# A change to a kernel

A Trainium2 kernel in raw Bass for eight cores. Each change is traced through the code before it is run; then its result is given, and at the end why.

## The inputs

From the reference program:

~~~python
D_MODEL = 1024
BATCH = 1
SEQ = 512
DEPTH = 1
MEM_LEN = 256
MLA_HEADS = 8
MLA_NOPE_DIM = 64
MLA_ROPE_DIM = 32
MLA_V_DIM = 64
MLA_Q_LORA = 384
MLA_KV_LORA = 256
FOX_HEADS = 8
FOX_HEAD_DIM = 64
MEM_HEADS = 4
MEM_HEAD_DIM = 128
N_BRANCHES = 3
D_FF = 2816
BLOCK_Q = 128
ROPE_THETA = 10000.0
LN_EPS = 1e-5
RMS_EPS = 1e-6
DEEPNORM_ALPHA = (2.0 * DEPTH) ** 0.25
DEEPNORM_BETA = (8.0 * DEPTH) ** -0.25
MLA_W = MLA_HEADS * MLA_V_DIM
FOX_W = FOX_HEADS * FOX_HEAD_DIM
MEM_W = MEM_HEADS * MEM_HEAD_DIM
IN_COLS = MLA_Q_LORA + MLA_KV_LORA + MLA_ROPE_DIM + 3 * FOX_W + FOX_HEADS + MEM_W + N_BRANCHES * D_MODEL
kernel_name = "hybrid_mla_fox_memxattn_macaron_deepnorm"
_drawn_inputs = setup_inputs
def setup_inputs(seed: int = 0) -> dict:
    key = jax.random.key(seed)
    ks = jax.random.split(key, 32)
    L = DEPTH
    def nrm(k, shape, scale):
        return jax.random.normal(k, shape, jnp.float32) * scale
    x = nrm(ks[0], (BATCH, SEQ, D_MODEL), 1.0)
    mem = nrm(ks[1], (BATCH, MEM_LEN, D_MODEL), 1.0)
    start = jax.random.randint(ks[2], (BATCH, 1), 0, 1024, dtype=jnp.int32)
    positions = (start + jnp.arange(SEQ, dtype=jnp.int32)[None, :]).astype(jnp.int32)
    return {
        "x": x,
        "mem": mem,
        "positions": positions,
        "ln1_g": 1.0 + nrm(ks[3], (L, D_MODEL), 0.02),
        "ln1_b": nrm(ks[4], (L, D_MODEL), 0.02),
        "ffn1_w_in": nrm(ks[5], (L, D_MODEL, 2 * D_FF), D_MODEL ** -0.5),
        "ffn1_w_down": nrm(ks[6], (L, D_FF, D_MODEL), D_FF ** -0.5 * DEEPNORM_BETA),
        "w_in": nrm(ks[7], (L, D_MODEL, IN_COLS), D_MODEL ** -0.5),
        "b_gate": nrm(ks[8], (L, N_BRANCHES * D_MODEL), 0.01),
        "mla_q_norm": 1.0 + nrm(ks[9], (L, MLA_Q_LORA), 0.02),
        "mla_w_uq": nrm(ks[10], (L, MLA_Q_LORA, MLA_HEADS * (MLA_NOPE_DIM + MLA_ROPE_DIM)), MLA_Q_LORA ** -0.5),
        "mla_kv_norm": 1.0 + nrm(ks[11], (L, MLA_KV_LORA), 0.02),
        "mla_w_ukv": nrm(ks[12], (L, MLA_KV_LORA, MLA_HEADS * (MLA_NOPE_DIM + MLA_V_DIM)), MLA_KV_LORA ** -0.5),
        "fox_b_f": 2.0 + nrm(ks[13], (L, FOX_HEADS), 0.5),
        "mem_w_kv": nrm(ks[14], (L, D_MODEL, 2 * MEM_W), D_MODEL ** -0.5),
        "w_br_mla": nrm(ks[15], (L, MLA_W, D_MODEL), MLA_W ** -0.5),
        "w_br_fox": nrm(ks[16], (L, FOX_W, D_MODEL), FOX_W ** -0.5),
        "w_br_mem": nrm(ks[17], (L, MEM_W, D_MODEL), MEM_W ** -0.5),
        "w_out": nrm(ks[18], (L, D_MODEL, D_MODEL), D_MODEL ** -0.5 * DEEPNORM_BETA),
        "ln2_g": 1.0 + nrm(ks[19], (L, D_MODEL), 0.02),
        "ln2_b": nrm(ks[20], (L, D_MODEL), 0.02),
        "ffn2_w_in": nrm(ks[21], (L, D_MODEL, 2 * D_FF), D_MODEL ** -0.5),
        "ffn2_w_down": nrm(ks[22], (L, D_FF, D_MODEL), D_FF ** -0.5 * DEEPNORM_BETA),
        "ln3_g": 1.0 + nrm(ks[23], (L, D_MODEL), 0.02),
        "ln3_b": nrm(ks[24], (L, D_MODEL), 0.02),
    }
def setup_inputs(seed=0):
    import zlib
    import numpy as np
    out = dict(_drawn_inputs(seed))
    spreads = {}
    factors = {'ln1_g': 2.942,
     'b_gate': 34.779,
     'mla_q_norm': 8.0,
     'mla_kv_norm': 8.0,
     'fox_b_f': 3.046,
     'ln2_g': 2.806,
     'ln2_b': 2.919,
     'ln3_g': 8.443,
     'ln3_b': 8.278}
    for name, (base, spread) in spreads.items():
        noise = np.random.default_rng([zlib.crc32(name.encode()), seed]).standard_normal(out[name].shape)
        drawn = base * np.exp(spread * noise) if base else spread * noise
        out[name] = __import__('jax').numpy.asarray(drawn.astype(out[name].dtype))
    for name, factor in factors.items():
        out[name] = (out[name] * factor).astype(out[name].dtype)
    return out
~~~

## The kernel

This version passes the check below. Parts that the changes do not touch are left out, as marked.

~~~python
from contextlib import ExitStack
import numpy as np
import concourse.bass as bass
from concourse import mybir
F32 = mybir.dt.float32
F32R = mybir.dt.float32r
I32 = mybir.dt.int32
ALU = mybir.AluOpType
ACT = mybir.ActivationFunctionType
AX = mybir.AxisListType
CORES = 8
P = 128
S, D, M = 512, 1024, 256
OWN = S // CORES
KD = D // P
NT = S // P
FF = 2816
NF = FF // P
HEADS, MEM_HEADS = 8, 4
NOPE, ROPE, DV = 64, 32, 64
# ... lines 21 to 24 left out
ALPHA = 2.0 ** 0.25
LN_EPS, RMS_EPS = 1e-5, 1e-6
NEG = -1e30
NB = 512
# ... lines 29 to 57 left out
BLOCK_ORDER = ([("up1", 2 * NF), ("dn1", NF), ("mk", 4), ("mv", 4)]
# ... lines 59 to 69 left out
FROM, USED, USES = [], {}, {}
def use(name, blocks):
    USED[name], USES[name] = len(FROM), len(blocks)
# ... lines 73 to 99 left out
PAIR_OF = {USED[f"p{_p}{_f}"]: (_f - PLAIN, _p) for _f in range(PLAIN, NF) for _p in "abcd"}
# ... lines 101 to 106 left out
LOADS += range(USED["dn1"], len(FROM))
SPLIT = [n for name in USED for n in uses_of(name)
         if name in ("dn1", "uK0", "kf") or name[:3] in ("ckv", "fv_") or name[:2] in ("up", "pa", "pb", "pc", "pd", "mk", "mv", "fk")]
GROUPS = []
for _s in STEPS:
    if _s[0] in "LTVt":
        continue
    if _s[:3] == "fv_":
        GROUPS += [f"fv{t}" for t in range(NT)] if _s == "fv_0" else []
# ... lines 116 to 120 left out
BANK = {g: i % 4 for i, g in enumerate(GROUPS)}
BY_VECTOR = {g for g in GROUPS if g in ("cqF", "fv3") or g[:2] in ("uV", "br") or g[0] in "gb"}
def ordinals(names):
    return {g: i + 1 for i, g in enumerate(names)}
# ... lines 125 to 128 left out
def shape_constants():
# ... lines 130 to 132 left out
    c[:, P + OWN:2 * P + OWN] = 1.0
    c[:, 2 * P + OWN:3 * P + OWN] = 0.5 * np.tile(np.eye(OWN), (2, 2))
    s = c[:, 3 * P + OWN:]
    half = ROPE // 2
    inv = (10000.0 ** (-np.arange(half, dtype=np.float64) / half)).astype(np.float32)
    s[NOPE:NOPE + half, 0] = inv
    s[NOPE + half:NOPE + ROPE, 0] = inv
    s[NOPE:NOPE + half, 1] = -1.0
    s[NOPE + half:NOPE + ROPE, 1] = 1.0
# ... lines 142 to 147 stand in the diff
    query = OWN * core + np.arange(P) % OWN
    mask = np.where(token[None, :] <= query[:, None], 0.0, NEG).astype(np.float32)
    seen = (token < OWN * (core + 1)).astype(np.float32)
    return mask, seen
def layer_program(nc, xT, x, memT, positions, weights, consts, mask_in, seen_in, ones_in, gate_bias, q_norm, kv_norm,
                  forget_bias, ln1_g, ln1_b, ln2_g, ln2_b, ln3_g, ln3_b, out):
    with ExitStack() as ctx:
        base = (nc.sbuf_base + 31) // 32 * 32
        limit = nc.sbuf_usable_end
# ... lines 157 to 171 left out
        xhi = at("xhi", [P, KD, S], F32R, 80)
        xlo = at("xlo", [P, KD, S], F32R, 96)
        hhi = at("hhi", [P, RING, S], F32R, 112)
        hlo = at("hlo", [P, RING, S], F32R, 120)
        silu = at("silu", [P, 2, S], F32, 128)
        X = at("X", [P, NT, D], F32, 80)
        own = X[:, 0, 0:NB]
        res = at("res", [P, 2, D], F32, 96)
        memstage = at("memstage", [P, KD, M], F32, 48)
        lng = at("lng", [P, D], F32, 32)
        lnb = at("lnb", [P, D], F32, 36)
        merged = at("merged", [P, NB], F32, 82)
        Kmla = at("Kmla", [P, HEADS, S], F32, 84)
        Vmla = at("Vmla", [P, NT, S], F32, 100)
        gates = at("gates", [P, 3, NB], F32, 108)
        mk = at("mk", [P, MEM_HEADS, M], F32, 140)
        mv = at("mv", [P, 2, 512], F32, 144)
        Vfox = at("Vfox", [P, NT, S], F32, 122)
        branch = at("branch", [P, NB], F32, 130)
# ... lines 191 to 202 left out
        ident, stacked = cst[:, 0:P], cst[:, P:P + OWN]
        ones, halves_mean = cst[:, P + OWN:2 * P + OWN], cst[:, 2 * P + OWN:3 * P + OWN]
        small = cst[:, 3 * P + OWN:]
        params = at("norm_gains_and_forget_bias", [P, 8], F32, 138 + CONSTS / 256)
        moments = at("moments", [P, 24], F32, 138 + (CONSTS + 8) / 256)
        stats = moments[:, 0:12].rearrange("p (a b) -> p a b", b=6)
        mvar, rstd = moments[:, 12:14], moments[:, 14:16]
# ... lines 210 to 233 left out
        q_sb = at("q_sb", [P, NB], F32, 177)
# ... lines 235 to 239 left out
        ln2 = [at(f"ln2_{i}", [P, NB], F32, 155 + 2 * i) for i in range(2)]
        ln3 = [at(f"ln3_{i}", [P, NB], F32, (130, 146)[i]) for i in range(2)]
        res2 = at("res2", [P, NB], F32, 140)
        x2 = at("x2", [P, NB], F32, 142)
        alpha_ident = at("alpha_ident", [P, P], F32, 152)
        halves_off = at("halves_off_mean", [P, P], F32, 152.5)
        ident_r = at("ident_r", [P, P], F32R, 148)
        res3_hi, res3_lo = at("res3_hi", [P, NB], F32R, 140), at("res3_lo", [P, NB], F32R, 144)
        x3 = at("x3", [P, NB], F32, 144)
# ... lines 249 to 251 left out
        ua = at("ua", [P, 2, NB], F32, 38)
        hid = at("hid", [P, 2, NB], F32, 42)
# ... lines 254 to 264 left out
        HI = [at(f"whi_{i}", [P, 1024], F32R, o) for i, o in enumerate((0, 4, 8, 12, 116))]
# ... lines 266 to 273 left out
        LATE = USED["dn1"] + 6
        def raw_places(n):
            if n in PAIR_OF:
                i, part = PAIR_OF[n]
                if part in "cd":
                    return [f"r{1 + i % 2}" if part == "c" else f"d{i % 2}"]
                return [f"x{4 + (part == 'b')}" if i == 0 else f"s{2 * ((i - 1) % 3) + (part == 'b')}"]
# ... lines 281 to 325 left out
        for n in SPLIT:
            if n >= FIRST:
                slots = [4] if FROM[n] in MEMORY else range(4 if n < USED["cq"] else 2)
                hi_place[n], hi_before[n] = oldest(slots, hi_place, lambda c: 0)
        ps = ctx.enter_context(nc.psum_tensor("ps", [P, 8, NB], F32))
        def sem(name):
            return ctx.enter_context(nc.semaphore(name))
        w_raw = {c: sem(f"w_raw_{c}") for c in raw_at}
        combo_sum, combo_hi, combo_lo = (sem(f"combo_{n}") for n in ("sum", "hi", "lo"))
        w_sums, p1_out, u2_out, u3_out = sem("w_sums"), sem("p1_out"), sem("u2_out"), sem("u3_out")
# ... lines 336 to 342 stand in the diff
        gb_in = [sem(f"gb_in{i}") for i in range(3)]
        x_hi, x_lo, zeroed = sem("x_hi"), sem("x_lo"), sem("zeroed")
        first_in = [sem(f"first_in{i}") for i in range(len(CHUNKS))]
        first_hi, first_lo = sem("first_hi"), sem("first_lo")
        silu_done, h_done, hs_hi, hs_lo = sem("silu_done"), sem("h_done"), sem("hs_hi"), sem("hs_lo")
        mT_hi, mT_lo = sem("mT_hi"), sem("mT_lo")
        y_done, ln_v, ln_sd = sem("y_done"), sem("ln_v"), sem("ln_sd")
        t_done, t_hi, t_lo = sem("t_done"), sem("t_hi"), sem("t_lo")
        mem_ev = sem("mem_ev")
        grp_done, ev_act, ev_vec = sem("grp_done"), sem("ev_act"), sem("ev_vec")
        rms_v, cq_n = sem("rms_v"), sem("cq_n")
        ck_v, ck_n, ck_hi, ck_lo = sem("ck_v"), sem("ck_n"), sem("ck_hi"), sem("ck_lo")
        tab_v, tab_s, fg_s, fg_v, rot = (sem(n) for n in ("tab_v", "tab_s", "fg_s", "fg_v", "rot"))
        k_rope = sem("k_rope")
        s_done, masked, mx_done, ex_done = sem("s_done"), sem("masked"), sem("mx_done"), sem("ex_done")
        rc_done, pn_done, pt_done, pt_ev = sem("rc_done"), sem("pn_done"), sem("pt_done"), sem("pt_ev")
        pv_done, o_ev = sem("pv_done"), sem("o_ev")
        gate_t, mg_v, own_moved, alpha_v = sem("gate_t"), sem("mg_v"), sem("own_moved"), sem("alpha_v")
        mt_done, mt_act, mt_vec = sem("mt_done"), sem("mt_act"), sem("mt_vec")
        n2_v, n2_mean, n2_sd, res3_v = sem("n2_v"), sem("n2_mean"), sem("n2_sd"), sem("res3_v")
        x2_done, x2_act, x2_vec = sem("x2_done"), sem("x2_act"), sem("x2_vec")
        ht_done, ht_ev = sem("ht_done"), sem("ht_ev")
        n3_v, n3_mean, n3_sd = sem("n3_v"), sem("n3_mean"), sem("n3_sd")
        low_by_pool = {n: USED["dn1"] < n < USED["cq"] for n in SPLIT}
# ... lines 367 to 372 left out
        def wait_group(eng, g):
            if g in NO_BLOCK:
                eng.wait_ge(grp_done, NO_BLOCK[g])
            else:
                name = {"uV3": "uK0", "fv3": "fv_3"}.get(g, g + "_1" if g[0] == "g" else g)
                eng.wait_ge(w_used, last_of(name) + 1)
# ... lines 379 to 402 left out
        HALF = (slice(0, S // 2), slice(S // 2, S))
        Z_AB, Z2, Z5 = (0, 2), 3, 1
        def zone(bank):
            return ps[:, bank, HALF[0]]
        blk = ctx.enter_context(nc.Block())
        @blk.sync
        def _(sp):
            def load(n):
                if n == LATE:
                    sp.wait_ge(w_used, USED["dn1"])
                if n == K_FREE:
                    sp.wait_ge(hs_lo, 8)
                    sp.dma_start(lng[:], ln1_g.partition_broadcast(P)).then_inc(ln1_in, 16)
                    sp.dma_start(lnb[:], ln1_b.partition_broadcast(P)).then_inc(ln1_in, 16)
                elif n == V_FREE:
                    sp.wait_ge(w_used, last_of("dn1") + 1)
                elif n == A_FIRST:
                    sp.wait_ge(t_done, NT)
                elif n == E_FREE:
                    sp.wait_ge(pv_done, 2)
                    wait_emptied(sp, "uV3")
                    sp.wait_ge(rot, 8)
                    sp.wait_ge(f_rows, 16 * 4)
                    sp.wait_ge(k_rope, 16)
                elif n == A_FREE:
                    sp.wait_ge(pv_done, 6)
                elif n in range(X_FREE, X_FREE + 8, 2):
                    sp.wait_ge(w_used, USED["fv_0"] + (n - X_FREE) // 2 + 1)
                elif n == X_FREE + 8:
                    sp.wait_ge(w_used, last_of("fv_3") + 1)
                elif n == P_FREE:
                    sp.wait_ge(pv_done, len(PAIRS))
                if raw_before[n] >= 0:
                    sp.wait_ge(w_used, raw_before[n] + 1)
                sp.dma_start(raw_of(n), weights[FROM[n], :, 0:WIDTH.get(n, 1024)]).then_inc(w_raw[raw_place[n]], 16)
            xk = xT.rearrange("(k p) n -> p k n", p=P)
            for i, (k, k_end) in enumerate(CHUNKS):
                sp.dma_start(xstage[:, k:k_end, :], xk[:, k:k_end, :]).then_inc(x_in[i], 16)
                if i >= 2:
                    first_blocks(sp, i)
# ... lines 443 to 445 left out
            sp.dma_start(cst[:], consts).then_inc(c_in, 16)
            sp.dma_start(mask[:], mask_in).then_inc(k_in, 16)
            with nc.allow_non_contiguous_dma(reason="small per-feature parameters"):
                sp.dma_start(params[:, 0:KQ], q_norm.rearrange("(c p) -> p c", p=P)).then_inc(k_in, 16)
                sp.dma_start(params[:, KQ:KQ + KKV], kv_norm.rearrange("(c p) -> p c", p=P)).then_inc(k_in, 16)
                sp.dma_start(params[0:HEADS, 5:6], forget_bias.rearrange("(p a) -> p a", a=1)).then_inc(k_in, 16)
            sp.dma_start(seen[0:HEADS, :], seen_in.partition_broadcast(HEADS)).then_inc(tab_in, 16)
            late = LOADS.index(USED["dn1"] + 14)
            for n in LOADS[early:late]:
                load(n)
                if n == USED[f"pb{PLAIN + 1}"]:
                    sp.dma_start(memstage[:], memT.rearrange("(k p) n -> p k n", p=P)).then_inc(mem_in, 16)
# ... lines 458 to 465 stand in the diff
            sp.dma_start(out[:, 0:NB], x3[LOW, :]).then_inc(y_out, 16)
            sp.wait_ge(y_out, 16 * 2)
        @blk.gpsimd
        def _(pool):
            nc.gpsimd.memset(zeros[:], 0.0).then_inc(zeroed, 1)
            for n in SPLIT[FIRST:]:
                if low_by_pool[n]:
                    pool.wait_ge(w_hi, highs[n])
                    nc.gpsimd.tensor_tensor(parts_of(n)[1][:], RAW[raw_place[n]][:], parts_of(n)[0][:].bitcast(F32),
                                            ALU.subtract).then_inc(w_lo_pool, 1)
# ... lines 476 to 482 stand in the diff
                by_halves(gates[:, i, :], gate_bias[br * D:(br + 1) * D], gb_in[i])
            pool.wait_ge(w_used, K_LAST)
            pool.dma_start(Kfox[NOPE + 1:NOPE + 2, :, :], ones_in[None]).then_inc(f_rows, 16)
            pool.dma_start(Qfox[NOPE:NOPE + 1, :, :], ones_in[None, :, 0:OWN]).then_inc(f_rows, 16)
            pool.wait_ge(rot, 4)
            pool.wait_ge(w_used, USED["uK0"])
            pool.dma_start(Kmla[NOPE:QK_MLA, :, :],
                           kf[NOPE:QK_MLA, :].unsqueeze(1).broadcast_to([ROPE, HEADS, S])).then_inc(k_rope, 16)
            pool.wait_ge(fg_v, 4)
# ... lines 492 to 496 left out
            pool.wait_ge(w_used, USED["a0"])
# ... lines 498 to 500 left out
        def _(act):
            upto = [FIRST]
            def high(n):
                i, part = PAIR_OF.get(n, (0, "a"))
                if part == "a":
                    wait_raw(act, n)
                else:
                    act.wait_ge(w_sums, 4 * i + SUMS_BEFORE[part])
                if hi_before[n] >= 0:
                    act.wait_ge(w_used, hi_before[n] + 1)
# ... lines 511 to 523 left out
            def load_table(func):
                nc.scalar.activation(unused, small[:, 2:3], func)
            R = slice(NOPE, QK_MLA)
            def hidden_part(f):
                act.wait_ge(h_done, f + 1)
                if f >= RING:
                    act.wait_ge(w_used, USED["dn1"] + f - RING + 1)
# ... lines 531 to 535 left out
            for i, (k, k_end) in enumerate(CHUNKS):
                cols = slice(k * P, k_end * P)
                act.wait_ge(x_in[i], 16)
                copy(xhi[:, k:k_end, :], xstage[:, k:k_end, :]).then_inc(x_hi, 1)
# ... lines 540 to 542 left out
            def mem_empty(dst, src, name):
                act.wait_ge(w_used, USED[name] + 1)
# ... lines 545 to 547 left out
            def silu_of(f):
                if f < PLAIN:
                    act.wait_ge(w_used, USED[f"up{f}"] + 1)
                    if f >= 2:
                        act.wait_ge(h_done, f - 1)
                    nc.scalar.activation(silu[:, f % 2, :], ps[:, 2 * (f % 2), :], ACT.Silu).then_inc(silu_done, 1)
                else:
                    act.wait_ge(c12, f - PLAIN + 1)
                    nc.scalar.activation(silu[:, f % 2, :], silu[:, f % 2, :], ACT.Silu).then_inc(silu_done, 1)
# ... lines 557 to 567 left out
            for f in range(PLAIN, NF):
# ... lines 569 to 572 left out
                copy(P1s[:], zone(Z_AB[f % 2])).then_inc(p1_out, 1)
# ... lines 574 to 579 left out
                copy(U2s[f % 2][:], zone(Z_AB[f % 2])).then_inc(u2_out, 1)
# ... lines 581 to 592 left out
                act.wait_ge(w_used, USED[f"pd{f}"] + 1)
                if i:
                    act.wait_ge(c22, i)
                copy(U3s[:], zone(Z_AB[f % 2])).then_inc(u3_out, 1)
                highs_after(USED[f"pd{f}"], USED["cq"])
            silu_of(NF - 1)
            act.wait_ge(c_in, 16)
            act.wait_ge(tab_v, 8)
            nc.scalar.activation(sines[R, :], angle[R, :], ACT.Sin, scale=small[R, 1:2]).then_inc(tab_s, 1)
            nc.scalar.activation(turned_abs[R, :], angle[R, :], ACT.Abs).then_inc(tab_s, 1)
            act.wait_ge(tab_s, 2)
            nc.scalar.activation(cosines[R, :], turned_abs[R, :], ACT.Sin, scale=-1.0,
                                 bias=small[R, 4:5]).then_inc(tab_s, 1)
            load_table(ACT.Sqrt)
            for f in range(RING, NF):
                hidden_part(f)
                highs_after(USED["dn1"] + f - RING, USED["cq"])
# ... lines 610 to 616 stand in the diff
                    copy(xq[:], turned(0)[:, :, LOW])
                copy(x1hi[:, :, t * P:(t + 1) * P], turned(t)).then_inc(t_hi, 1)
            deviation(P, ln_v, 3, ln_sd)
            deviation(P, ln_v, 9, ln_sd)
            turn_high(0)
            turn_high(1)
            deviation(P, ln_v, 15, ln_sd)
            def empty(g, dst, src, scale=None):
                wait_group(act, g)
                copy(dst, src, scale).then_inc(ev_act, 1)
# ... lines 627 to 629 left out
            for st in STEPS:
# ... lines 631 to 635 left out
                elif st in ("mq", "fq"):
                    if st == "mq":
                        deviation(P, ln_v, 21, ln_sd)
# ... lines 639 to 645 left out
                elif st == "kf":
                    wait_group(act, st)
                    act.wait_ge(k_in, 16 * 4)
                    nc.scalar.activation(kf[0:HEADS, :], ps[0:HEADS, bank, :], ACT.Identity,
                                         bias=params[0:HEADS, 5:6]).then_inc(fg_s, 1)
                    copy(kf[R, :], ps[R, bank, :]).then_inc(ev_act, 1)
                elif st == "ssq":
                    wait_group(act, st)
                    nc.scalar.activation(rq[:], ps[:, bank, 0:OWN], ACT.Sqrt, scale=1.0 / QL,
                                         bias=small[:, 3:4]).then_inc(ev_act, 1)
                elif st == "ssk":
                    wait_group(act, st)
                    nc.scalar.activation(rk[:], ps[:, bank, :], ACT.Sqrt, scale=1.0 / KVL,
                                         bias=small[:, 3:4]).then_inc(ev_act, 1)
# ... lines 660 to 665 left out
                    nc.scalar.activation(fsum[0:HEADS, :], fsum[0:HEADS, :], ACT.Ln, bias=1.0).then_inc(fg_s, 1)
# ... lines 667 to 685 left out
                elif st[:3] == "fv_":
                    if st == "fv_3":
                        for t in range(NT - 1):
                            empty(f"fv{t}", Vfox[:, t, :], ps[:, BANK[f"fv{t}"], :])
                elif st == "uV1":
                    act.wait_ge(t_done, NT)
                    copy(own[HIGH, :], X[LOW, 0, NB:D]).then_inc(own_moved, 1)
                elif st[0] == "L":
# ... lines 694 to 700 left out
                    nc.scalar.activation(prob[:, a % 2, 0:pair_keys(kind)], src, ACT.Exp, bias=nmax[:, a % 2:a % 2 + 1],
# ... lines 702 to 723 left out
            def deviation_of_halves(v, done):
                act.wait_ge(v, 4)
                nc.scalar.activation(rstd[:, 0:1], var, ACT.Sqrt, bias=small[:, 2:3]).then_inc(done, 1)
# ... lines 727 to 742 left out
            load_table(ACT.Sqrt)
            deviation_of_halves(n3_v, n3_sd)
            act.wait_ge(n3_v, 8)
            act.dma_start(out[:, NB:D], x3[HIGH, :]).then_inc(y_out, 16)
        @blk.vector
        def _(dve):
            upto = [sum(n < USED["cq"] for n in SPLIT)]
            def low(n):
                if not low_by_pool[n]:
# ... lines 752 to 754 left out
                    nc.vector.tensor_tensor(parts_of(n)[1][:], RAW[raw_place[n]][:], parts_of(n)[0][:].bitcast(F32),
                                            ALU.subtract).then_inc(w_lo_vec, 1)
# ... lines 757 to 760 left out
            def rest(dst, src, hi):
                return nc.vector.tensor_tensor(dst, src, hi.bitcast(F32), ALU.subtract)
            R = slice(NOPE, QK_MLA)
# ... lines 764 to 766 left out
            def rotary_angles(stage):
# ... lines 768 to 774 left out
                if stage == 0:
                    dve.wait_ge(tab_in, 32)
                    dve.wait_ge(c_in, 16)
                    nc.vector.tensor_scalar(angle[R, :], pos[R, :], small[R, 0:1], None, ALU.mult).then_inc(tab_v, 1)
                    dve.wait_ge(tab_v, 1)
                    nc.vector.tensor_scalar(turns[R, :], angle[R, :], 0.5 / np.pi, magic, ALU.mult, ALU.add
                                            ).then_inc(tab_v, 1)
                    dve.wait_ge(tab_v, 2)
                    nc.vector.tensor_scalar(turns[R, :], turns[R, :], magic, None, ALU.subtract).then_inc(tab_v, 1)
                    return
                for n in (2 * stage - 2, 2 * stage - 1):
                    dve.wait_ge(tab_v, 3 + n)
                    nc.vector.scalar_tensor_tensor(angle[R, :], turns[R, :], -parts[n], angle[R, :], ALU.mult,
                                                   ALU.add).then_inc(tab_v, 1)
# ... lines 789 to 792 left out
            def combo_sums():
                b11, b12 = xstage[:, 0:4, HALF[0]], xstage[:, 0:4, HALF[1]]
                b21, b22 = xstage[:, 4:8, HALF[0]], xstage[:, 4:8, HALF[1]]
                nc.vector.tensor_tensor(COMBO["T1"][:], b12, b11, ALU.subtract).then_inc(combo_sum, 1)
                nc.vector.tensor_tensor(COMBO["T3"][:], b22, b12, ALU.subtract).then_inc(combo_sum, 1)
                low(FIRST)
                dve.wait_ge(combo_sum, 1)
                nc.vector.tensor_tensor(COMBO["T2"][:], b22, COMBO["T1"][:], ALU.subtract).then_inc(combo_sum, 1)
                dve.wait_ge(combo_sum, 3)
                nc.vector.tensor_tensor(COMBO["T4"][:], b21, COMBO["T2"][:], ALU.subtract).then_inc(combo_sum, 1)
# ... lines 803 to 808 left out
            def pair_sums(f, part):
# ... lines 810 to 813 left out
                if part == 0:
                    wait_raw(dve, USED[f"pa{f}"])
                    wait_raw(dve, USED[f"pb{f}"])
                    if i >= 2:
                        dve.wait_ge(w_used, USED[f"pd{f - 2}"] + 1)
                    nc.vector.tensor_tensor(d[:], a[:, 0:512], b[:, 0:512], ALU.subtract).then_inc(w_sums, 1)
                    nc.vector.tensor_tensor(c[:, 512:1024], b[:, 0:512], b[:, 512:1024], ALU.add).then_inc(w_sums, 1)
                elif part == 1:
                    dve.wait_ge(w_sums, 4 * i + 2)
                    nc.vector.tensor_tensor(c[:, 0:512], c[:, 512:1024], a[:, 0:512], ALU.subtract).then_inc(w_sums, 1)
                else:
                    dve.wait_ge(w_sums, 4 * i + 3)
                    nc.vector.tensor_tensor(b[:, 0:512], a[:, 512:1024], c[:, 0:512], ALU.subtract).then_inc(w_sums, 1)
            def join_11(f):
                dve.wait_ge(p1_out, f - PLAIN + 1)
                dve.wait_ge(w_used, USED[f"pa{f}"] + 1)
                nc.vector.tensor_tensor(silu[:, f % 2, HALF[0]], P1s[:], zone(Z2), ALU.add).then_inc(c11, 1)
            def join_22(f):
                dve.wait_ge(u3_out, f - PLAIN + 1)
                nc.vector.tensor_tensor(h[:, f, HALF[1]], U3s[:], zone(Z5), ALU.add).then_inc(c22, 1)
            def join_12(f):
                dve.wait_ge(p3_done, f - PLAIN + 1)
                dve.wait_ge(u2_out, f - PLAIN + 1)
                nc.vector.tensor_tensor(silu[:, f % 2, HALF[1]], U2s[f % 2][:], zone(Z5), ALU.add).then_inc(c12, 1)
            def hidden(f):
# ... lines 839 to 851 stand in the diff
                dve.wait_ge(x_hi, i + 1)
                rest(xlo[:, k:k_end, :], xstage[:, k:k_end, :], xhi[:, k:k_end, :]).then_inc(x_lo, 1)
                dve.wait_ge(first_hi, i + 1)
                rest(LO_FIRST[:, :, cols], RAW_FIRST[:, :, cols], HI_FIRST[:, :, cols]).then_inc(first_lo, 1)
            combo_sums()
            hidden(0)
            hidden(1)
            for part in range(3):
                pair_sums(PLAIN, part)
            low(USED[f"pa{PLAIN}"])
            for i in range(len(COMBO)):
                combo_low(i)
            for f in range(PLAIN, NF):
# ... lines 865 to 882 left out
                if f > PLAIN:
                    hidden(f - 1)
                low(USED[f"pb{f}"])
                if f == MEM_AFTER - 1:
                    dve.wait_ge(w_used, USED[f"pb{PLAIN}"] + 1)
                    dve.wait_ge(mT_hi, 1)
                    rest(mTlo[:], memstage[:], mThi[:]).then_inc(mT_lo, 1)
                elif 9 <= f < 12:
                    rotary_angles(f - 9)
# ... lines 892 to 897 stand in the diff
            for f in range(RING, NF):
                hidden_rest(f)
            def norm(t):
                r = res[:, t % 2, :]
                y = ps[:, 2 * t:2 * t + 2, :].rearrange("p a n -> p (a n)")
                if t < NT - 1:
# ... lines 904 to 922 stand in the diff
                dve.wait_ge(t_hi, t + 1)
                rest(x1lo[:, :, t * P:(t + 1) * P], turned(t), x1hi[:, :, t * P:(t + 1) * P]).then_inc(t_lo, 1)
            norm(0); norm(1); turn_low(0); turn_low(1)
            norm(2); norm(3); turn_low(2); turn_low(3)
            dve.wait_ge(k_in, 16 * 4)
            swap = [(k + ROPE // 2) % ROPE for k in range(ROPE)]
            def rotate(v, t, sin, cos, first):
                if first:
                    dve.wait_ge(rot, first)
                nc.vector.stream_shuffle(t, v, swap).then_inc(rot, 1)
                dve.wait_ge(rot, first + 1)
                nc.vector.tensor_tensor(t, t, sin, ALU.mult).then_inc(rot, 1)
                nc.vector.tensor_tensor(v, v, cos, ALU.mult).then_inc(rot, 1)
                dve.wait_ge(rot, first + 3)
                nc.vector.tensor_tensor(v, v, t, ALU.add).then_inc(rot, 1)
            H8 = slice(0, HEADS)
            for st in STEPS:
                bank = BANK.get(st)
                if st[:3] == "ckv":
                    j = int(st[3])
                    wait_emptied(dve, st)
                    nc.vector.tensor_tensor(csq[:, j, :], craw[:, j, :], craw[:, j, :], ALU.mult).then_inc(ck_v, 1)
                    if j == KKV - 1:
                        dve.wait_ge(ck_v, KKV)
                        nc.vector.tensor_tensor(csq[:, 0, :], csq[:, 0, :], csq[:, 1, :], ALU.add).then_inc(ck_v, 1)
                elif st == "cqF":
# ... lines 949 to 952 left out
                    nc.vector.tensor_tensor(cTsq[:], cT[:], cT[:], ALU.mult).then_inc(rms_v, 1)
                elif st == "ssq":
# ... lines 955 to 957 left out
                    for k in range(KQ):
                        nc.vector.scalar_tensor_tensor(cT[:, k, :], cT[:, k, :], params[:, k:k + 1], rq[:], ALU.mult,
                                                       ALU.mult).then_inc(cq_n, 1)
                elif st == "ssk":
# ... lines 962 to 964 left out
                    for k in range(KKV):
                        nc.vector.scalar_tensor_tensor(craw[:, k, :], craw[:, k, :], params[:, KQ + k:KQ + k + 1], rk[:],
                                                       ALU.mult, ALU.mult).then_inc(ck_n, 1)
# ... lines 968 to 970 left out
                elif st == "V1":
# ... lines 972 to 979 left out
                    nc.vector.scalar_tensor_tensor(fneg[H8, :], kf[H8, :], 0.0, fsum[H8, :], ALU.min,
                                                   ALU.subtract).then_inc(fg_v, 1)
                    dve.wait_ge(fg_v, 1)
                    nc.vector.tensor_tensor_scan(fsum[H8, :], seen[H8, :], fneg[H8, :], 0.0, ALU.mult,
                                                 ALU.add).then_inc(fg_v, 1)
                    dve.wait_ge(fg_v, 2)
                    nc.vector.tensor_scalar(fneg[H8, 0:OWN], fsum[H8, 0:OWN], -1.0, None, ALU.mult).then_inc(fg_v, 1)
                    nc.vector.tensor_scalar(fneg[H8, OWN:S], fsum[H8, OWN:S], fsum[H8, S - 1:S], -1.0,
                                            ALU.subtract, ALU.mult).then_inc(fg_v, 1)
# ... lines 989 to 992 left out
                elif st == "fk3":
                    dve.wait_ge(s_done, 6)
                    nc.vector.tensor_scalar(alpha_ident[:], ident, ALPHA, None, ALU.mult).then_inc(alpha_v, 1)
                    nc.vector.tensor_tensor(halves_off[:], ident, halves_mean, ALU.subtract).then_inc(alpha_v, 1)
                elif st == "fv_3":
                    wait_group(dve, "fv3")
                    nc.vector.tensor_copy(Vfox[:, NT - 1, :], ps[:, BANK["fv3"], :]).then_inc(ev_vec, 1)
                elif st[0] == "g" and st[-1] == "1":
# ... lines 1001 to 1003 left out
                    nc.vector.tensor_tensor(gates[:, i, :], gates[:, i, :], ps[:, BANK[st[:2]], :],
                                            ALU.add).then_inc(ev_vec, 1)
                elif st[:2] == "br":
# ... lines 1007 to 1014 left out
                    for part, cols in enumerate([slice(0, NB)] if i < 2 else COLUMN_HALVES):
                        nc.vector.scalar_tensor_tensor(dst[:, cols], gates[:, i, cols], 1.0, ps[:, bank, cols], ALU.add,
                                                       ALU.mult).then_inc(mg_v if i == 2 and part == 0 else ev_vec, 1)
                    if i == 1:
                        wait_emptied(dve, st)
                        nc.vector.tensor_tensor(merged[:], merged[:], branch[:], ALU.add).then_inc(mg_v, 1)
                elif st[0] == "L":
# ... lines 1022 to 1027 left out
                    if kind != "mem":
                        if a >= 2:
                            dve.wait_ge(pt_done, a - 1)
                        nc.vector.tensor_tensor(prob[:, a % 2, :], src, mask[:], ALU.add).then_inc(masked, 1)
                        dve.wait_ge(masked, a - 1)
                        src = prob[:, a % 2, :]
                    nc.vector.tensor_reduce(nmax[:, c], src, AX.X, ALU.max, negate=True).then_inc(mx_done, 1)
# ... lines 1035 to 1037 left out
                    nc.vector.tensor_scalar(prob[:, a % 2, 0:n], prob[:, a % 2, 0:n], rinv[:, c], None,
                                            ALU.mult).then_inc(pn_done, 1)
# ... lines 1040 to 1042 left out
            nc.vector.tensor_scalar(mT[:, 4:8, :], ps[:, 6, 0:4 * OWN].rearrange("p (k q) -> p k q", q=OWN), 0.5, None,
                                    ALU.mult).then_inc(mt_vec, 1)
            def own_norm(g, gain, bias, dst, v, mean, sd, p_in):
                y = ps[:, BANK[g], :]
                wait_group(dve, g)
                nc.vector.bn_stats(stats[:, 0, :], y).then_inc(v, 1)
                dve.wait_ge(v, 1)
                nc.vector.bn_aggr(mvar, moments[:, 0:6]).then_inc(v, 1)
# ... lines 1051 to 1053 left out
                nc.vector.scalar_tensor_tensor(var, delta, delta, both[:, 1:2], ALU.mult, ALU.add).then_inc(v, 1)
                dve.wait_ge(p_in, 16 * 4)
                nc.vector.scalar_tensor_tensor(res2[:], y, both[:, 0:1], gain[:], ALU.subtract, ALU.mult).then_inc(v, 1)
                dve.wait_ge(sd, 1)
                nc.vector.reciprocal(rstd[:, 0:1], rstd[:, 0:1]).then_inc(v, 1)
                dve.wait_ge(v, 6)
                for cols in COLUMN_HALVES:
                    nc.vector.scalar_tensor_tensor(dst[:, cols], res2[:, cols], rstd[:, 0:1], bias[:, cols], ALU.mult,
                                                   ALU.add).then_inc(v, 1)
# ... lines 1063 to 1066 left out
            nc.vector.tensor_copy(ident_r[:], ident).then_inc(res3_v, 1)
            nc.vector.tensor_scalar(res3_hi[:], x2[:], ALPHA, None, ALU.mult).then_inc(res3_v, 1)
            dve.wait_ge(res3_v, 2)
            nc.vector.scalar_tensor_tensor(res3_lo[:], x2[:], ALPHA, res3_hi[:].bitcast(F32), ALU.mult,
                                           ALU.subtract).then_inc(res3_v, 1)
            for j, w in enumerate(UP2_CHUNKS):
# ... lines 1073 to 1076 left out
                nc.vector.scalar_tensor_tensor(hid[:, j % 2, 0:w], ua[:, j % 2, 0:w], 0.5, ps[:, BANK[f"b{j}"], 0:w],
                                               ALU.mult, ALU.mult).then_inc(ev_vec, 1)
            own_norm("dn2", *ln3, x3, n3_v, n3_mean, n3_sd, ln3_in)
        @blk.tensor
        def _(pe):
            mm = nc.tensor.matmul
# ... lines 1083 to 1091 left out
            def feature_block(n, bank, xs, width=S):
# ... lines 1093 to 1095 left out
                ins.then_inc(w_used, 1)
            def own_columns(ns, lhs, width, bank, k0=0, chunks=None, fresh=True):
                for i, n in enumerate(ns):
                    wait_raw(pe, n)
                    k = k0 + i
                    for half, rows in enumerate((LOW, HIGH)):
                        ins = mm(ps[rows, bank, 0:width], lhs[:, k, :], raw_of(n)[:, half * width:(half + 1) * width],
                                 start=fresh and k == 0, stop=k == (chunks or len(ns)) - 1)
                    ins.then_inc(w_used, 1)
            def own_chunks(ns, lhs, width, bank):
                for i, n in enumerate(ns):
                    wait_raw(pe, n)
                    for half, rows in enumerate((LOW, HIGH)):
                        ins = mm(ps[rows, bank, 0:width], lhs[:, 2 * i + half, :],
                                 raw_of(n)[:, half * width:(half + 1) * width],
                                 start=i == 0, stop=i == len(ns) - 1)
                    ins.then_inc(w_used, 1)
            pe.wait_ge(zeroed, 1)
            for _ in range(6):
                mm(ps[:, 7, 0:M], zeros[:, 0:P], zeros[:], start=True, stop=True)
            for i, (k, k_end) in enumerate(CHUNKS):
                pe.wait_ge(x_lo, i + 1)
                pe.wait_ge(first_lo, i + 1)
                for n in range(FIRST):
                    for kk in range(k, k_end):
                        ins = feature_part(n, kk, n, (xhi, xlo))
                    if k_end == KD:
                        ins.then_inc(w_used, 1)
# ... lines 1124 to 1128 left out
            def memory_values(j):
                n = USED[f"mv{j}"]
                wait_low(pe, n)
                for k in range(2):
                    for kb in range(2):
                        for i, (mp, w) in enumerate(passes((mThi, mTlo), parts_of(n))):
                            ins = mm(ps[:, 6 + kb, :], mp[:, 2 * j + k, kb * P:(kb + 1) * P], weights_of(w, NB)[:, k, :],
                                     start=j == 0 and k == 0 and i == 0, stop=j == 3 and k == 1 and i == 2)
                ins.then_inc(w_used, 1)
            xs = [xhi, xlo]
            FACTOR = {"B11": [x_[:, 0:4, HALF[0]] for x_ in xs], "B21": [x_[:, 4:8, HALF[0]] for x_ in xs],
                      "B22": [x_[:, 4:8, HALF[1]] for x_ in xs]}
            FACTOR |= {k: [COMBO_HI[k], COMBO_LO[k]] for k in COMBO}
            def product(n, half, factor, bank, fresh=False):
                for k in range(KD // 2):
                    for i, (w, xp) in enumerate(passes(parts_of(n), FACTOR[factor])):
                        w_k = w[:, half * 512:(half + 1) * 512].rearrange("p (k m) -> p k m", m=P)[:, k, :]
                        ins = mm(zone(bank), w_k, xp[:, k, :], start=fresh and k == 0 and i == 0,
                                 stop=k == KD // 2 - 1 and i == 2, skip_group_check=not fresh)
# ... lines 1148 to 1152 left out
            def fourth_product(f):
                pe.wait_ge(u3_out, f - PLAIN + 1)
                product(USED[f"pb{f}"], 1, "T4", Z_AB[f % 2]).then_inc(w_used, 1)
            def products(f):
                i, mine = f - PLAIN, Z_AB[f % 2]
# ... lines 1158 to 1163 left out
                product(a, 1, "B21", Z2, fresh=True).then_inc(w_used, 1)
# ... lines 1165 to 1176 left out
                product(c, 1, "T1", Z5, fresh=True).then_inc(w_used, 1)
                wait_low(pe, d)
                pe.wait_ge(u2_out, i + 1)
                product(d, 0, "T3", mine).then_inc(w_used, 1)
            for f in range(FIRST // 2, NF):
                if f < PLAIN:
                    pe.wait_ge(h_done, f - 1)
                    for ab in range(2):
                        feature_block(USED[f"up{f}"] + ab, 2 * (f % 2) + ab, (xhi, xlo))
                else:
                    products(f)
                if MEM_AFTER <= f < MEM_AFTER + 4:
                    memory_keys(f - MEM_AFTER)
                elif MEM_AFTER + 4 <= f < MEM_AFTER + 8:
                    memory_values(f - MEM_AFTER - 4)
            def token_block(n, f, t, start, stop):
# ... lines 1193 to 1199 stand in the diff
                for k in range(KD):
# ... lines 1201 to 1223 stand in the diff
                for f in range(NF - RING, NF):
                    n = USED["dn1"] + f
                    if t == 0:
                        pe.wait_ge(hs_lo, f + 1)
                        wait_low(pe, n)
                    ins = token_block(n, f, t, False, f == NF - 1)
                    if t == NT - 1:
                        ins.then_inc(w_used, 1)
                    elif f == NF - 1:
# ... lines 1233 to 1235 left out
            def folds(src, size, count, bank):
                for i in range(count):
                    half = i % 2 if size is None else 0
                    if size is None:
                        o = ps[64 * half:64 * half + 64, bank, (i // 2) * OWN:(i // 2 + 1) * OWN]
# ... lines 1241 to 1244 left out
                    ins = mm(o, src[:, cols], stacked, start=True, stop=True)
# ... lines 1246 to 1254 left out
            for st in STEPS:
# ... lines 1256 to 1260 left out
                elif st in ("cq", "mq", "fq"):
                    own_chunks(uses_of(st), xq, QL if st == "cq" else NB, bank)
                elif st[0] == "g":
                    if st[-1] == "0":
                        free_bank(st[:2])
                    own_columns(uses_of(st), xq, NB, BANK[st[:2]], 4 * int(st[-1]), KD)
                elif st[:3] == "ckv" or st[:2] == "fk" or st == "kf":
                    if st == "ckv0":
                        pe.wait_ge(t_lo, NT)
# ... lines 1270 to 1279 left out
                elif st == "uqF":
                    wait_emptied(pe, "uq")
                    for i in range(HEADS // 2):
                        ins = nc.tensor.transpose(ps[0:QK_MLA, bank, i * P:(i + 1) * P],
                                                  uq_sb[:, i * QK_MLA:(i + 1) * QK_MLA], ident)
                    ins.then_inc(grp_done, 1)
                elif st == "ssq":
                    pe.wait_ge(rms_v, 1)
                    for k in range(KQ):
                        ins = mm(ps[:, bank, 0:OWN], ones, cTsq[:, k, :], start=k == 0, stop=k == KQ - 1)
                    ins.then_inc(grp_done, 1)
                elif st == "ssk":
                    pe.wait_ge(ck_v, KKV + 1)
                    mm(ps[:, bank, :], ones, csq[:, 0, :], start=True, stop=True).then_inc(grp_done, 1)
# ... lines 1294 to 1296 left out
                elif st[:2] == "uK":
                    p = int(st[2])
                    pe.wait_ge(ck_lo, 1)
                    for k in range(KKV):
                        n = USED["uK0"] + k
                        wait_low(pe, n)
                        for i, (w, c) in enumerate(passes(parts_of(n), (ckhi, cklo))):
                            ins = mm(ps[:, bank, :], weights_of(w, P)[:, p, :], c[:, k, :],
                                     start=k == 0 and i == 0, stop=k == KKV - 1 and i == 2)
                    ins.then_inc(grp_done, 1)
                elif st[:2] == "uV":
                    t = int(st[2])
                    for k in range(KKV):
                        n = USED["uK0"] + k
                        for i, (c, w) in enumerate(passes((ckhi, cklo), parts_of(n))):
                            ins = mm(ps[:, bank, :], c[:, k, t * P:(t + 1) * P], weights_of(w, NB)[:, 1, :],
                                     start=k == 0 and i == 0, stop=k == KKV - 1 and i == 2)
                        if t == NT - 1:
                            ins.then_inc(w_used, 1)
                    if t < NT - 1:
                        ins.then_inc(grp_done, 1)
                elif st[:3] == "fv_":
# ... lines 1319 to 1321 left out
                    for t in range(NT):
# ... lines 1323 to 1331 left out
                    ins.then_inc(w_used, 1)
# ... lines 1333 to 1418 left out
            def average_moments(v, mean):
                pe.wait_ge(v, 2)
                mm(ps[:, 6, 0:2], halves_mean, mvar, start=True, stop=True)
                mm(ps[:, 6, 2:3], halves_off[:], mvar[:, 0:1], start=True, stop=True).then_inc(mean, 1)
            average_moments(n2_v, n2_mean)
            pe.wait_ge(o_ev, len(PAIRS))
            for half in range(2):
                pe.wait_ge(n2_v, 7 + half)
# ... lines 1427 to 1491 left out
        for half in range(2):
# ... lines 1493 to 1543 left out
~~~

## The check

Each version is built for the chip and then run in the instruction-level simulator with its race detector on. The run must end, and the outputs must be finite and agree with the reference within bounds. A version can fail by a data race, a semaphore race, a deadlock, NaN or inf, wrong values, a read of memory that it has not written, or a refusal by the build. The simulator fills memory that was never written with NaN and refuses most reads of bytes that still belong to an earlier tile.

## Change 1, to the kernel above

~~~diff
--- before.py
+++ after.py
@@ -142,6 +142,7 @@
     s[:, 2] = LN_EPS
     s[:, 3] = RMS_EPS
     s[:, 4] = np.pi / 2
+    s[:, 5] = LN_EPS / ALPHA ** 2
     return c
 def causal_constants(core):
     token = (np.arange(S) + OWN * core) % S
@@ -336,7 +337,7 @@
         p1_done, p3_done, p6_done, c11, c12, c22 = sem("p1_done"), sem("p3_done"), sem("p6_done"), sem("c11"), sem("c12"), sem("c22")
         w_hi, w_lo_pool, w_lo_vec, w_used = sem("w_hi"), sem("w_lo_pool"), sem("w_lo_vec"), sem("w_used")
         x_in = [sem(f"x_in{i}") for i in range(len(CHUNKS))]
-        xt_in = [sem(f"xt_in{t}") for t in range(NT)]
+        x_added, ident_done = sem("x_added"), sem("ident_done")
         c_in, k_in, mem_in = sem("c_in"), sem("k_in"), sem("mem_in")
         ln1_in, ln2_in, ln3_in = sem("ln1_in"), sem("ln2_in"), sem("ln3_in")
         tab_in, f_rows, y_out = sem("tab_in"), sem("f_rows"), sem("y_out")
@@ -458,8 +459,6 @@
                 if n == USED[f"pb{PLAIN + 2}"]:
                     sp.wait_ge(w_used, FIRST)
                     sp.dma_start(pos[NOPE:QK_MLA, :], positions.partition_broadcast(ROPE)).then_inc(tab_in, 16)
-            for t in range(NT):
-                sp.dma_start(X[:, t, :], x[t * P:(t + 1) * P, :]).then_inc(xt_in[t], 16)
             for n in LOADS[late:]:
                 load(n)
             sp.wait_ge(n3_v, 8)
@@ -476,7 +475,7 @@
             def by_halves(dst, src, s):
                 for half, rows in enumerate((LOW, HIGH)):
                     pool.dma_start(dst[rows, :], src[half * NB:(half + 1) * NB].partition_broadcast(OWN)).then_inc(s, 16)
-            pool.wait_ge(w_used, USED["dn1"])
+            pool.wait_ge(x_added, 1)
             for i, br in enumerate(GATE_ORDER):
                 if i == 2:
                     pool.wait_ge(w_used, last_of("dn1") + 1)
@@ -610,7 +609,7 @@
             act.wait_ge(c_in, 16)
             def deviation(q, src_sem, count, done):
                 act.wait_ge(src_sem, count)
-                nc.scalar.activation(rstd[0:q, 0:1], mvar[0:q, 1:2], ACT.Sqrt, bias=small[0:q, 2:3]).then_inc(done, 1)
+                nc.scalar.activation(rstd[0:q, 0:1], mvar[0:q, 1:2], ACT.Sqrt, bias=small[0:q, 5:6]).then_inc(done, 1)
             def turn_high(t):
                 act.wait_ge(t_done, t + 1)
                 if t == 0:
@@ -839,13 +838,13 @@
                 dve.wait_ge(silu_done, f + 1)
                 if f < PLAIN:
                     dve.wait_ge(w_used, USED[f"up{f}"] + 2)
-                    nc.vector.scalar_tensor_tensor(h[:, f, :], silu[:, f % 2, :], 0.5, ps[:, 2 * (f % 2) + 1, :],
+                    nc.vector.scalar_tensor_tensor(h[:, f, :], silu[:, f % 2, :], 0.5 / ALPHA, ps[:, 2 * (f % 2) + 1, :],
                                                    ALU.mult, ALU.mult).then_inc(h_done, 1)
                 else:
                     dve.wait_ge(w_used, USED[f"pb{f}"] + 1)
-                    nc.vector.scalar_tensor_tensor(h[:, f, HALF[0]], silu[:, f % 2, HALF[0]], 0.5, zone(Z_AB[f % 2]),
+                    nc.vector.scalar_tensor_tensor(h[:, f, HALF[0]], silu[:, f % 2, HALF[0]], 0.5 / ALPHA, zone(Z_AB[f % 2]),
                                                    ALU.mult, ALU.mult)
-                    nc.vector.scalar_tensor_tensor(h[:, f, HALF[1]], silu[:, f % 2, HALF[1]], 0.5, h[:, f, HALF[1]],
+                    nc.vector.scalar_tensor_tensor(h[:, f, HALF[1]], silu[:, f % 2, HALF[1]], 0.5 / ALPHA, h[:, f, HALF[1]],
                                                    ALU.mult, ALU.mult).then_inc(h_done, 1)
             for i, (k, k_end) in enumerate(CHUNKS):
                 cols = slice(k * P, k_end * P)
@@ -892,6 +891,8 @@
                 elif f > MEM_AFTER + 8 and f - MEM_AFTER - 9 < RING:
                     hidden_rest(f - MEM_AFTER - 9)
             low(USED["dn1"])
+            dve.wait_ge(c_in, 16)
+            nc.vector.tensor_copy(ident_r[:], ident).then_inc(ident_done, 1)
             join_22(NF - 1)
             join_12(NF - 1)
             hidden(NF - 1)
@@ -904,19 +905,16 @@
                     dve.wait_ge(y_done, t + 1)
                 else:
                     dve.wait_ge(w_used, last_of("dn1") + 1)
-                dve.wait_ge(xt_in[t], 16)
                 dve.wait_ge(ln1_in, 32)
                 if t:
                     dve.wait_ge(ln_v, 6 * t)
-                nc.vector.scalar_tensor_tensor(r, X[:, t, :], ALPHA, y, ALU.mult, ALU.add).then_inc(ln_v, 1)
-                dve.wait_ge(ln_v, 6 * t + 1)
-                nc.vector.bn_stats(stats[:, 0, :], r[:, 0:NB])
-                nc.vector.bn_stats(stats[:, 1, :], r[:, NB:D]).then_inc(ln_v, 1)
+                nc.vector.bn_stats(stats[:, 0, :], y[:, 0:NB])
+                nc.vector.bn_stats(stats[:, 1, :], y[:, NB:D]).then_inc(ln_v, 2)
                 dve.wait_ge(ln_v, 6 * t + 2)
                 nc.vector.bn_aggr(mvar, moments[:, 0:12]).then_inc(ln_v, 1)
                 dve.wait_ge(ln_sd, t + 1)
                 nc.vector.reciprocal(rstd[:, 0:1], rstd[:, 0:1]).then_inc(ln_v, 1)
-                nc.vector.scalar_tensor_tensor(r, r, mvar[:, 0:1], lng[:], ALU.subtract, ALU.mult).then_inc(ln_v, 1)
+                nc.vector.scalar_tensor_tensor(r, y, mvar[:, 0:1], lng[:], ALU.subtract, ALU.mult).then_inc(ln_v, 1)
                 dve.wait_ge(ln_v, 6 * t + 5)
                 nc.vector.scalar_tensor_tensor(X[:, t, :], r, rstd[:, 0:1], lnb[:], ALU.mult, ALU.add).then_inc(ln_v, 1)
             def turn_low(t):
@@ -1193,7 +1191,8 @@
                 for i, (hp, w) in enumerate(passes((hhi, hlo), parts_of(n))):
                     for half in range(2):
                         ins = mm(ps[:, 2 * t + half, :], hp[:, f % RING, t * P:(t + 1) * P],
-                                 w[:, half * NB:(half + 1) * NB], start=start and i == 0, stop=stop and i == 2)
+                                 w[:, half * NB:(half + 1) * NB], start=start and i == 0, stop=stop and i == 2,
+                                 skip_group_check=True)
                 return ins
             def turn_tile(t):
                 pe.wait_ge(ln_v, 6 * (t + 1))
@@ -1201,23 +1200,35 @@
                     ins = nc.tensor.transpose(ps[:, 2 * t + k // 4, (k % 4) * P:(k % 4 + 1) * P],
                                               X[:, t, k * P:(k + 1) * P], ident)
                 ins.then_inc(t_done, 1)
+            def add_x(t):
+                for half in range(2):
+                    for k in range(4):
+                        for i, part in enumerate((xhi, xlo)):
+                            ins = mm(ps[:, 2 * t + half, k * P:(k + 1) * P], part[:, 4 * half + k, t * P:(t + 1) * P],
+                                     ident_r[:], start=k == 0 and i == 0, stop=False, skip_group_check=True)
+                return ins
             pe.wait_ge(mem_ev, 6)
+            pe.wait_ge(ident_done, 1)
+            for t in (2, 3):
+                add_x(t)
             for f in range(2):
                 pe.wait_ge(hs_lo, f + 1)
                 wait_low(pe, USED["dn1"] + f)
                 for t in (2, 3):
-                    token_block(USED["dn1"] + f, f, t, f == 0, False)
+                    token_block(USED["dn1"] + f, f, t, False, False)
                 if f == 0:
                     third_product(NF - 1)
                     fourth_product(NF - 1)
             pe.wait_ge(h_done, NF)
+            add_x(0)
+            add_x(1).then_inc(x_added, 1)
             for f in range(NF - RING):
                 n = USED["dn1"] + f
                 if f >= 2:
                     pe.wait_ge(hs_lo, f + 1)
                     wait_low(pe, n)
                 for t in (0, 1) if f < 2 else range(NT):
-                    ins = token_block(n, f, t, f == 0, False)
+                    ins = token_block(n, f, t, False, False)
                 ins.then_inc(w_used, 1)
             pe.wait_ge(c_in, 16)
             for t in range(NT):
~~~

### Trace

1. The diff, hunk by hunk.
 - `shape_constants`: new column `s[:, 5] = LN_EPS / ALPHA ** 2`.
 - Semaphores: four `xt_in` become `x_added` and `ident_done`.
 - Sync queue: the four loads of `x` into `X` (80 to 96 KiB) go.
 - Pool queue: the gate-bias loads wait `x_added >= 1` instead of `w_used >= USED["dn1"]`.
 - `deviation`: bias column 2 becomes 5.
 - `hidden`: the factor 0.5 becomes 0.5 / ALPHA, in three places.
 - Vector: `ident_r` (148 to 148.5 KiB) is copied from `ident` before `join_22(NF - 1)`.
 - `norm`: the residual add goes; `bn_stats` and the centring read PSUM `y`; one increment becomes 2.
 - `token_block`: `skip_group_check=True`.
 - PE: `add_x` opens banks 4 to 7 and later 0 to 3; `token_block` never starts a group.

2. Algebra. The old row was r = ALPHA·x + f, with eps. The new row is x + f/ALPHA = r/ALPHA. Its variance is var/ALPHA², and eps/ALPHA² makes the root exactly the old one divided by ALPHA, so the normalized row is unchanged. All three branches of `hidden` are scaled: `f < PLAIN`, HALF[0] and HALF[1]. Is column 5 also taken by a norm that was not rescaled? `deviation_of_halves` keeps `small[:, 2:3]`, and the four `deviation` calls all take `ln_v` counts 3, 9, 15 and 21. Closed.

3. Does column 5 exist in `small`? The printed columns were 0 to 4. The width `CONSTS` and the creation of `c` are left out. `params` starts at CONSTS/256 KiB past 138, so a column inside CONSTS cannot touch it. The printed lines show no fault; the width stays unverified.

4. Orientation of `add_x`. The stationary operand is `part[:, 4 * half + k, t * P:(t + 1) * P]`: 128 features by 128 tokens. The moving operand is the 128 by 128 identity. The matmul computes lhsT.T @ rhs, so out[token, feature] = x[token, feature]. For t=2, half=1, k=3 it reads chunk 7, tokens 256 to 383, and writes bank 5, columns 384 to 511. `y` joins banks 2t and 2t+1 as features 0 to 1023, so feature 7·128 + j is right. xhi + xlo rebuilds x.

5. Written bits. In bank 4 the first matmul (k=0, i=0) has start. The Trainium skill's PSUM page says this clears the bits of the whole 2 KiB bank on the quadrants written, here all four, and sets those of the columns written. The second, k=0 i=1, adds. For k=1, i=0 the bits are clear, so it overwrites; i=1 adds. After k=3 all 512 columns are set. `token_block(..., False, False)` adds on every column. No later start in the same bank precedes the stop at f = NF-1. Banks 0 to 3 follow the same course. `third_product` and `fourth_product`, issued between f=0 and f=1, use zones in banks 0 to 3 and cannot clear banks 4 to 7. Closed.

6. Banks free at `add_x`? Banks 4 to 7: `pe.wait_ge(mem_ev, 6)` still precedes them. Banks 0 to 3: `pe.wait_ge(h_done, NF)` precedes. The last `hidden` follows both last joins, and those follow the ScalarE copies through `p1_out`, `u2_out` and `u3_out`. Closed.

7. Can `ident_done` deadlock? PE now waits for it before `third_product(NF - 1)`. Vector signals it after `low(USED["dn1"])` and before `join_12(NF - 1)`, which needs `p3_done`. PE already had `wait_low(pe, USED["dn1"])` ahead of the third product, and `low_by_pool` is false for dn1 itself, so Vector had to get this far anyway. The extra wait `c_in >= 16` is met by the early constants load; `rotary_angles(0)` waits for the same one. No cycle.

8. Who else owns 148 to 148.5 KiB at that time? `mv` is 4 KiB from 144, so it ends at 148. `res3_lo`, `x3` and `ln3` end at 148 or lower. `alpha_ident` starts at 152. The printed lines name no other tensor there. The places of COMBO, `xstage`, the raw slots and the rotary tables are left out, so this cannot be settled. It is the largest open point: another owner read by the last products, or written before `add_x(1)` ends, would make a race. The later copy into `ident_r` writes the same values, far after `add_x`.

9. Lifetime of `xhi` (80 to 96) and `xlo` (96 to 112). Both must now outlive the products. Overlays:
 - `gates` rows 0 and 1, at 108 to 112, meet xlo chunks 6 and 7. The pool queue waits for `x_added`, set by the last matmul of `add_x(1)`, which PE issues after `add_x(2)`, `(3)` and `(0)`. The skill states that matmuls complete in program order, so all reads are over. That also implies the old threshold.
 - `X` and `res` are first written in `norm(0)`, after `y_done >= 1`, later in PE order than every `add_x`.
 - `Kmla` and `Vmla` are filled after dn1.
 - The first weight loads from `LATE` wait only `w_used >= USED["dn1"]`, earlier than `add_x(0)`. Do they land in xlo? The removed `X` loads came after the load of dn1+13, so loads dn1+6 to dn1+13 are eight of 4 KiB, 32 KiB. 80 to 96 had to take X and 108 to 112 the gates in the old version, so those eight cannot all have been in the x area. One at 104 to 108 is not excluded by printed lines. The places are left out.

10. The count of `ln_v`. For t=0: `bn_stats` pair 2, `bn_aggr` 3, `reciprocal` 4, centring 5, final 6. The waits 6t+2, 6t+5, 6(t+1), and ScalarE's 3, 9, 15, 21 all match. For t=3 the base is 18: 20, 21, 22, 23, 24. An increment of 2 comes from a compute instruction; the skill's overview says compute semaphores step by 1. Whether the builder refuses 2 is not shown; no printed wait falls between the two units. The first `bn_stats` has no increment of its own, but it is on the same strict FIFO queue, its output is a disjoint slice, and the second one's completion carries the signal.

11. Operands and PSUM reuse in `norm`. The centring has one PSUM tensor `y`, an SBUF tensor `lng` and a pointer scalar: at most one PSUM tensor input, legal. It is now the last read of y, with increment 5; `turn_tile(t)` overwrites banks 2t and 2t+1 only after `ln_v >= 6 * (t + 1)`. During `norm(0)` PE works in other banks. `mvar` is visible, because `ln_sd` follows `bn_aggr`. Each bn_stats covers 512 elements in one bank. The wait on `xt_in` left together with its loads; no printed wait on it remains.

12. `add_x` reads `ident_r`, written as F32R, with F32R stationary operands; matching types, 128 output columns, one bank. The first reader follows `ident_done`. Closed.

13. Weighing. The scaling, written bits, counts and cross-engine waits all close on printed lines. The riskiest new access is the read of xlo after the products; for the gates it is closed by `pool.wait_ge(x_added, 1)`. Open remain the owner of 148 KiB, the LATE weight places, the width of `small` and the increment of 2. The changed pool wait shows that xlo's longer life was followed. The forecast is a pass, with a data race at 148 KiB or under the LATE loads as the main alternative.

Verdict before the run: it passes the check (chance of passing: 64 in 100).

### Result

The version passed the check. It also gave the right result on a Trainium2 chip.

## Why change 1 passed

A near version deadlocked:

~~~text
DeadlockException: Deadlock detected!
simulate(): machine quiescent with 5 timeline(s) still parked — deadlock:
  Core 0: DVE waits for PE, PE waits for DVE.
  Core 0: DVE is stuck at I-2313 (EventSemaphore, just before kernel.py:836): p3_done (Sem152) is 18 and must be >= 19. PE I-4817 (Matmult, kernel.py:1144) would add 1, but comes 60 instructions after I-4757, where PE is stuck.
  Core 0: PE is stuck at I-4757 (EventSemaphore, just before kernel.py:1207): ident_done (Sem167) is 0 and must be >= 1. DVE I-2321 (TensorCopy, kernel.py:898) would add 1, but comes 8 instructions after I-2313, where DVE is stuck.
[cut]
~~~

From that version to this one:

~~~diff
--- before.py
+++ after.py
@@ -892,9 +892,9 @@
                     hidden_rest(f - MEM_AFTER - 9)
             low(USED["dn1"])
+            dve.wait_ge(c_in, 16)
+            nc.vector.tensor_copy(ident_r[:], ident).then_inc(ident_done, 1)
             join_22(NF - 1)
             join_12(NF - 1)
             hidden(NF - 1)
-            dve.wait_ge(c_in, 16)
-            nc.vector.tensor_copy(ident_r[:], ident).then_inc(ident_done, 1)
             for f in range(RING, NF):
                 hidden_rest(f)
~~~

The place most easily broken is the new handshake between the engines. PE now runs `pe.wait_ge(ident_done, 1)` before `add_x(2)` and `add_x(3)`, and only afterwards issues `third_product(NF - 1)` and `fourth_product(NF - 1)`. The wait therefore needs an increment that Vector can reach without those products.

This version places the `tensor_copy` into `ident_r` after `low(USED["dn1"])` and before `join_22(NF - 1)` and `join_12(NF - 1)`. The only wait added in front of it is `c_in`, which a load fills.

The near version had the copy after `hidden(NF - 1)`. Its message shows the cycle. DVE is stuck at I-2313 on `p3_done`, 18 where 19 is needed. PE's Matmult I-4817 would supply that count, but PE is stuck 60 instructions earlier, at I-4757, on `ident_done`. The copy I-2321 would supply that one, 8 instructions behind DVE's own stop. The rule, taken from the code and confirmed by the message, is that each engine passes its waits in program order, so the signal must precede the `p3_done` wait.

The sums hold too. `add_x` starts each bank once, at `k == 0 and i == 0`, and `token_block` never starts. By the PSUM page the cleared columns are overwritten and later writes add.

The trace in hindsight. The forecast was right. Step 7 decided it: the copy comes before `join_12(NF - 1)`, so there is no cycle. Steps 8 and 9 left the owner of the `ident_r` bytes and the places of the `LATE` loads open, and steps 3 and 10 left the width of `small` and the increment of 2 open. All rested on lines left out or builder behaviour not shown. The pass settles them for this build: the race detector reported nothing, the values agreed, and the increment was accepted.

To carry over. When a change makes one engine wait for a value another engine prepares, check that the preparing instruction stands before every wait of its own engine that needs work the first engine issues after the new wait.
